# A change to a kernel

A Trainium2 kernel in raw Bass. Each change is traced through the code before it is run; then its result is given, and at the end why.

## The inputs

From the reference program:

~~~python
D_MODEL = 1024
BATCH = 1
SEQ = 256
DEPTH = 2
MEM_LEN = 256
CONV_DIM = 512
CONV_WIDTH = 3
MLA_HEADS = 8
QK_NOPE_DIM = 64
QK_ROPE_DIM = 32
V_HEAD_DIM = 64
Q_RANK = 384
KV_RANK = 256
ROPE_BASE = 10000.0
Q_BLOCK = 128
XATTN_HEADS = 4
XATTN_HEAD_DIM = D_MODEL // XATTN_HEADS
N_EXPERTS = 64
TOP_K = 8
N_GROUPS = 8
TOPK_GROUPS = 4
EXPERT_DIM = 256
SHARED_DIM = 256
ROUTE_SCALE = 2.5
LN_EPS = 1e-5
RMS_EPS = 1e-6
DEEPNORM_ALPHA = (2 * DEPTH) ** 0.25
DEEPNORM_BETA = (8 * DEPTH) ** -0.25
IN_SPLIT_SIZES = (CONV_DIM, CONV_DIM, CONV_DIM, Q_RANK, KV_RANK, QK_ROPE_DIM, D_MODEL, D_MODEL)
IN_DIM = 3 * CONV_DIM + Q_RANK + KV_RANK + QK_ROPE_DIM + 2 * D_MODEL
kernel_name = 'hybrid_conv_mla_memxattn_moe_deepnorm'
~~~

The reference program's inputs, by name, type and shape:

~~~text
x: float32 [1, 256, 1024]
mem: float32 [1, 256, 1024]
positions: int32 [1, 256]
w_in: float32 [2, 1024, 4256]
w_conv: float32 [2, 3, 1, 512]
w_conv_out: float32 [2, 512, 1024]
q_norm: float32 [2, 384]
w_uq: float32 [2, 384, 768]
kv_norm: float32 [2, 256]
w_uk: float32 [2, 256, 512]
w_uv: float32 [2, 256, 512]
w_attn_out: float32 [2, 512, 1024]
w_mix_out: float32 [2, 1024, 1024]
ln1_g: float32 [2, 1024]
ln1_b: float32 [2, 1024]
w_xq: float32 [2, 1024, 1024]
w_xk: float32 [2, 1024, 1024]
w_xv: float32 [2, 1024, 1024]
w_xo: float32 [2, 1024, 1024]
ln2_g: float32 [2, 1024]
ln2_b: float32 [2, 1024]
w_router: float32 [2, 1024, 64]
router_bias: float32 [2, 64]
w_gate: float32 [2, 64, 1024, 256]
w_up: float32 [2, 64, 1024, 256]
w_down: float32 [2, 64, 256, 1024]
ws_gate: float32 [2, 1024, 256]
ws_up: float32 [2, 1024, 256]
ws_down: float32 [2, 256, 1024]
ln3_g: float32 [2, 1024]
ln3_b: float32 [2, 1024]
~~~

## The kernel

This version passes the check below. Parts that the changes do not touch are left out, as marked.

~~~python
from contextlib import ExitStack
import numpy as np
import concourse.bass as bass
from concourse import mybir
ALU = mybir.AluOpType
ACT = mybir.ActivationFunctionType
AX_X = mybir.AxisListType.X
F32 = mybir.dt.float32
F32R = mybir.dt.float32r
I32 = mybir.dt.int32
P = 128
D_MODEL = 1024
SEQ = 256
DEPTH = 2
MEM_LEN = 256
CONV_DIM = 512
CONV_WIDTH = 3
HEADS = 8
NOPE = 64
ROPE = 32
HALF_ROPE = ROPE // 2
QK = NOPE + ROPE
V_DIM = 64
# ... lines 24 to 27 left out
X_DIM = D_MODEL // X_HEADS
EXPERTS = 64
TOP_K = 8
GROUPS = 8
TOP_GROUPS = 4
EXPERT_DIM = 256
# ... lines 34 to 36 left out
ALPHA = (2 * DEPTH) ** 0.25
MLA_SCALE = QK ** -0.5
X_SCALE = X_DIM ** -0.5
TT = SEQ // P
KC = D_MODEL // P
BANK = 512
SLOT = KC * BANK
RING = 6
UNITS = 8
# ... lines 46 to 53 stand in the diff
BODY_PAIRS = 2 * BATCH
BODIES = PAIRS // BODY_PAIRS
FIRST_BANKS = (3, 1, 2)
RING_USES = 3 * BODY_PAIRS // UNITS
PADDED = EXPERTS + 2 * BATCH
MASKED = -1e30
FAR = 1e4
TAKEN = 3e30
IN_B, IN_C, IN_H = 0, CONV_DIM, 2 * CONV_DIM
IN_Q = 3 * CONV_DIM
IN_KV = IN_Q + Q_RANK
# ... lines 65 to 72 left out
WORK = 4
# ... lines 74 to 78 left out
SETUP_USES = 1
BANK_USES = [len(range(b, n_jobs, WORK)) for b in range(WORK)]
def job(stage, i=0):
# ... lines 82 to 84 left out
LOADS = ["xk0", "cq", "ckv_uv", "c", "h", "b", "uq_uk", "ga0", "ga1", "gb0", "gb1", "conv_out", "attn_out",
         "mix0", "mix1", "xk1", "xq0", "xq1", "xv0", "xv1", "xo0", "xo1", "shared", "down_router"]
DENSE_USES = len(LOADS) // RING
# ... lines 88 to 97 left out
def build_trunk(nc, x, mem, positions, w_in, w_conv, w_conv_out, q_norm, w_uq, kv_norm, w_uk, w_uv,
                w_attn_out, w_mix_out, ln1_g, ln1_b, w_xq, w_xk, w_xv, w_xo, ln2_g, ln2_b,
                w_router, router_bias, w_gate, w_up, w_down, ws_gate, ws_up, ws_down, ln3_g, ln3_b, out):
    with ExitStack() as ctx:
        def sb(name, shape, dt=F32):
            return ctx.enter_context(nc.sbuf_tensor(name, shape, dt))
        def sem(name):
            return ctx.enter_context(nc.semaphore(name))
        ring = sb("ring", [P, RING, SLOT])
        memT = sb("memT", [P, KC, MEM_LEN])
# ... lines 108 to 113 left out
        ident_r = sb("ident_r", [P, P], F32R)
# ... lines 115 to 141 left out
        with (nc.sbuf_tensor("X", [P, TT, D_MODEL], F32) as X, nc.sbuf_tensor("XT", [P, KC, SEQ], F32) as XT,
              nc.sbuf_tensor("arena", [P, 20 * 1024], F32) as arena):
# ... lines 144 to 150 left out
        x_lo = sb("x_lo", [P, TT, D_MODEL], F32R)
        x_hi = sb("x_hi", [P, TT, D_MODEL], F32R)
        K = 1024
        KEYS = 2 * K
# ... lines 155 to 176 left out
        S = view(6 * K, HEADS, 3 * P)
# ... lines 178 to 185 left out
        xkT = arena[:, 0:KEYS].rearrange("p (c m) -> p c m", c=KC)
        xkT_own = view(2 * K, KC // 2, MEM_LEN)
        xV_ahead = arena[:, 0:K].rearrange("p (t d) -> p t d", t=TT)
# ... lines 189 to 218 left out
        unit = [ring[:, u, :] if u < RING else ahead[:, u - RING, :] for u in range(UNITS)] + [arena[:, 0:SLOT]]
# ... lines 220 to 226 left out
        work = [ctx.enter_context(nc.psum_tensor(f"work{b}", [P, BANK], F32)) for b in range(WORK)]
        moe_sum = [ctx.enter_context(nc.psum_tensor(f"moe_sum{b}", [P, BANK], F32)) for b in range(4)]
# ... lines 229 to 243 left out
        memory_filled = sem("memory_filled")
        memory_taken = sem("memory_taken")
        slot_loaded = [sem(f"slot_loaded{s}") for s in range(UNITS + 1)]
# ... lines 247 to 251 left out
        x_hi_ready = sem("x_hi_ready")
# ... lines 253 to 280 left out
        gated_ready = sem("gated_ready")
# ... lines 282 to 286 left out
        gather_ready = [sem("gather_ready_a"), sem("gather_ready_b")]
# ... lines 288 to 293 left out
        def alone(eng, s, value):
            eng.wait_ge(s, value)
            eng.sem_inc(passed, 1)
        def ordered(eng, s):
            n, last = [0], [None]
            def step(ins):
                n[0] += 1
                last[0] = (s, n[0])
                return ins.then_inc(s, 1)
            def tell(ins, semaphore, value):
                last[0] = (semaphore, value)
                return ins.then_inc(semaphore, 1)
# ... lines 306 to 308 left out
            def settle():
                if last[0]:
                    eng.wait_ge(*last[0])
# ... lines 312 to 317 left out
        def wait_filled(eng, l, stage, i=0):
            b, n = job(stage, i)
            eng.wait_ge(filled[b], l * BANK_USES[b] + n)
            return work[b]
        def wait_taken(eng, l, stage, count=None, first=0):
            last = {}
            for i in range(first, JOBS[stage] if count is None else first + count):
                b, n = job(stage, i)
                last[b] = n
            for b, n in last.items():
                eng.wait_ge(taken[b], l * BANK_USES[b] + n)
        def in_halves(q, j):
            return q < 3 if j == 0 else q >= BATCH if j is None else False
        def gathers_on(j):
            return j is not None and j < LONG_BODIES - 1
        def in_ring(l, n):
# ... lines 334 to 342 stand in the diff
            if j is None:
                return m % UNITS, m // UNITS + 1
            n = order_of(l, j, m)
            return in_ring(l, n), uses_of(l, n)
        def units_used(u, l, base, body, j):
            if u == UNITS:
                return l * (LONG_ENDS[0] // LONG)
            n = body * RING_USES - l if j is None else base * RING_USES
            return n + (l + 1) * DENSE_USES if u < RING else n + DEPTH
        def snap(eng, value):
# ... lines 353 to 364 stand in the diff
            m2 = mem.rearrange("o s d -> (o s) d")
            sp.sem_inc(slot_loaded[0], 16)
            for t in range(TT):
                sp.dma_start(mem_sb[:, t, :], m2[t * P:(t + 1) * P, :]).then_inc(mem_loaded[t], 16)
            x2 = x.rearrange("o s d -> (o s) d")
            by_feature = {"cq": (IN_Q, Q_RANK), "c": (IN_C, BANK), "h": (IN_H, BANK), "b": (IN_B, BANK),
                          "ga0": (IN_GA, BANK), "ga1": (IN_GA + BANK, BANK),
                          "gb0": (IN_GB, BANK), "gb1": (IN_GB + BANK, BANK)}
            square = {"xk": w_xk, "xq": w_xq, "xv": w_xv}
            def layer_of(w, l):
                return w[bass.ds(l, 1)].rearrange("o k n -> (o k) n")
            def sources(name, l, s):
                if name in by_feature or name[:-1] in square:
                    if name in by_feature:
                        at, n = by_feature[name]
                        w = layer_of(w_in, l)
                    else:
                        n = BANK if l == 0 or name[:-1] == "xq" else BANK // 2
                        at = n * int(name[-1])
                        w = layer_of(square[name[:-1]], l)
                    v = w[:, at:at + n].rearrange("(p k) n -> p k n", k=KC)
                    dst = chunks(s, KC, n)
# ... lines 387 to 395 left out
                if name in ("conv_out", "attn_out"):
                    w = layer_of(w_conv_out if name == "conv_out" else w_attn_out, l)
                    v = w.rearrange("(k p) n -> p k n", p=P)
                    dst = chunks(s, 4, D_MODEL)
                    return [(dst[:, 0:2], v[:, 0:2]), (dst[:, 2:4], v[:, 2:4])]
                if name in ("mix0", "mix1", "xo0", "xo1"):
                    at = BANK * int(name[-1])
                    w = layer_of(w_mix_out if name[:3] == "mix" else w_xo, l)
                    v = w[:, at:at + BANK].rearrange("(k p) n -> p k n", p=P)
                    dst = chunks(s, KC, BANK)
# ... lines 406 to 426 left out
            def load_ln(l, g, b, which):
                sp.wait_ge(ln_applied, l * 3 + which + 1)
                for j, w in ((0, g), (1, b)):
                    sp.dma_start(gb[:, j, :], w[bass.ds(l, 1)].rearrange("o d -> (o d)").partition_broadcast(P)
# ... lines 431 to 434 left out
            def wait_unit_read(m, pairs, halves):
                q, part = divmod(m - UNITS, 3)
                if part == 2:
                    alone(sp, down_filled[1], snap(sp, pairs + (q + 1)))
                else:
                    split = q >= 0 and in_halves(q, None)
# ... lines 441 to 453 stand in the diff
                    split = in_halves(q % BODY_PAIRS, q // BODY_PAIRS)
                    alone(sp, gate_up_done, snap(sp, (base + 1) * (2 * BODY_PAIRS) + (2 * q + (part if split else 1) + 1)))
            more, start = sp.alloc_register("sp_rounds"), sp.alloc_register("sp_start")
            base = 0
            for l in range(DEPTH):
                for n, name in enumerate(LOADS):
                    s = n % RING
                    if n < RING:
                        wait_unit_read(UNITS * RING_USES + s, base * BODY_PAIRS, base * (2 * BODY_PAIRS))
                    else:
                        wait_read(l, n - RING)
                    if name == "xq1":
                        load_ln(l, ln1_g, ln1_b, 0)
                    for i, (dst, src) in enumerate(sources(name, l, s)):
                        if l == 0 and n == 0 and i == 0:
                            sp.dma_start(dst, src).then_inc(first_half_loaded, 16)
                        else:
                            sp.dma_start(dst, src).then_inc(slot_loaded[s], 16)
                    if l == 0 and n == 0:
                        sp.dma_start(X[:, :, :], x2.rearrange("(t p) d -> p t d", p=P)).then_inc(x_loaded, 16)
                load_ln(l, ln2_g, ln2_b, 1)
                def load_unit(m, pair_first, j=None, experts=range(2)):
                    u, (q, part) = place_of(l, m, j)[0], divmod(m, 3)
                    for i in experts:
                        dst = unit[u][:, i * SLOT // 2:(i + 1) * SLOT // 2]
                        if part == 2:
                            dst = dst.rearrange("p (k n) -> p k n", k=2)
                            src = e_down[bass.ds(pair_first + i, 1)].rearrange("o p k d -> (o p) k d")
                        elif in_halves(q, j):
                            dst = dst.rearrange("p (e n) -> p e n", e=2)
                            src = (e_gate, e_up)[i][bass.ds(pair_first, 2), :, part * (KC // 2):(part + 1) * (KC // 2), :
                                                    ].rearrange("e p k f -> p e (k f)")
                        else:
                            dst = dst.rearrange("p (k n) -> p k n", k=KC)
                            src = (e_gate, e_up)[i][bass.ds(pair_first + part, 1)].rearrange("o p k f -> (o p) k f")
                        sp.dma_start(dst, src).then_inc(slot_loaded[u], 16)
                first = [l * EXPERTS + 2 * q for q in range(BODY_PAIRS)]
                for m in (0, 1):
                    wait_read(l, len(LOADS) - RING + m)
# ... lines 493 to 500 left out
                if l > 0:
                    b, n = job("xoT", X_HEADS - 1)
                    alone(sp, filled[b], l * BANK_USES[b] + n)
                    load_unit(UNITS, first[UNITS // 3], 0, (0,))
                for m in (2, 3):
                    wait_read(l, len(LOADS) - RING + m)
                    load_unit(m, first[m // 3], 0)
                load_unit(7, first[2], 0)
                alone(sp, ln_applied, l * 3 + 3)
                load_unit(UNITS, first[UNITS // 3], 0, (1,))
                for m in (4, 5):
                    wait_read(l, len(LOADS) - RING + m)
                    load_unit(m, first[m // 3], 0)
                def load_body(body, pair_firsts):
                    pairs, halves = snap(sp, (body + 1) * BODY_PAIRS), snap(sp, (body + 1) * (2 * BODY_PAIRS))
                    for m in range(UNITS * RING_USES):
# ... lines 517 to 523 stand in the diff
                    for half in range(2):
                        ks = slice(half * KC // 2, (half + 1) * KC // 2)
                        sp.dma_start(dst[:, ks], src[:, ks]).then_inc(slot_loaded[in_ring(l, n)], 16)
# ... lines 527 to 536 stand in the diff
                sp.reg_mov(start, LONG_BODIES)
                with sp.Fori(0, more) as r:
                    with sp.Fori(start, BODIES) as i:
                        load_body(sp.snap(base + r * BODIES + i), [sp.snap(n) for n in firsts(i)])
                    sp.reg_mov(start, 0)
                    alone(sp, routing_ready, l + 1)
                    sp.reg_load(more, rounds[0:1, bass.ds(l, 1)])
                alone(sp, down_filled[1], snap(sp, (base + LONG_BODIES + 1) * BODY_PAIRS))
                load_ln(l, ln3_g, ln3_b, 2)
                base = sp.value_load(bodies[0:1, l + 1:l + 2], min_val=BODIES * (l + 1), max_val=4 * BODIES * DEPTH)
            out_tiles = out.rearrange("o (t p) d -> p (o t) d", p=P)
            sp.wait_ge(layer_done, 1)
            sp.dma_start(out_tiles[:, 0, :], X[:, 0, :]).then_inc(out_stored, 16)
            for half in range(2):
                cols = slice(half * BANK, (half + 1) * BANK)
                sp.wait_ge(layer_done, half + 2)
                sp.dma_start(out_tiles[:, 1, cols], X[:, 1, cols]).then_inc(out_stored, 16)
            sp.wait_ge(out_stored, 48)
        @block.gpsimd
        def _(pool):
# ... lines 557 to 567 left out
            tell(pool.affine_select(out=ident[:, :], in_=ident[:, :], compare_op=ALU.not_equal, fill=1.0,
                                    base=0, pattern=[[-1, P]], channel_multiplier=1), ident_ready, 1)
            tell(pool.affine_select(out=earlier[:, :], in_=earlier[:, :], compare_op=ALU.is_ge, fill=1.0,
                                    base=0, pattern=[[-1, P]], channel_multiplier=1), consts_ready, 2)
# ... lines 572 to 578 left out
            def inverse_root(dst, src, ready):
                pool.tensor_tensor(dst, src, minus_half[:, :], ALU.pow).then_inc(ready, 1)
            for l in range(DEPTH):
# ... lines 582 to 591 left out
                for c in (0, 2):
                    m = mask[:, c * P:(c + 1) * P]
                    ins = pool.affine_select(out=m, in_=m, compare_op=ALU.is_ge, fill=MASKED,
                                             base=0, pattern=[[-1, P]], channel_multiplier=1)
                    if c == 0:
                        step(ins)
                    else:
                        ins.then_inc(mask_ready, 1)
# ... lines 600 to 602 left out
                def apply_norm(which, t):
# ... lines 604 to 606 left out
                    step(pool.tensor_tensor(X[:, t, :], XN[:, t, :], gb[:, 0, :], ALU.mult))
                    settle()
                    ins = pool.tensor_tensor(X[:, t, :], X[:, t, :], gb[:, 1, :], ALU.add)
                    if t == TT - 1:
                        ins.then_inc(ln_applied, 1)
                    elif which == 1:
                        ins.then_inc(first_applied, 1)
                    else:
                        step(ins)
                for which in range(2):
                    for t in range(TT):
                        root(which, t)
# ... lines 619 to 625 stand in the diff
                if l < DEPTH - 1:
                    for t in range(TT):
                        apply_norm(2, t)
                restart()
        @block.tensor
        def _(pe):
            seen = {}
            def wait_stages(l, *stages):
                last = {}
                for stage in stages:
                    for i in range(JOBS[stage]):
                        b, n = job(stage, i)
                        last[b] = max(n, last.get(b, 0))
# ... lines 639 to 648 left out
            def close_job(mm, stage, i=0):
                mm.then_inc(filled[job(stage, i)[0]], 1)
            def wait_load(uses, name):
                n = LOADS.index(name)
                pe.wait_ge(slot_loaded[n % RING], snap(pe, (uses + (n // RING + 1)) * 32))
                return n % RING
            def accumulate(dst, pairs, arrived=None):
                for k, (a, b) in enumerate(pairs):
                    if arrived:
                        arrived(k)
                    mm = pe.matmul(dst, a, b, start=(k == 0), stop=(k == len(pairs) - 1))
                return mm
            def wait_job(l, stage, i):
                bank, n = job(stage, i)
                if n > seen.get(bank, -1):
                    pe.wait_ge(taken[bank], l * BANK_USES[bank] + n)
# ... lines 665 to 675 left out
            pe.sem_inc(gate_up_done, 2 * BODY_PAIRS)
            pe.sem_inc(down_filled[1], BODY_PAIRS)
            for u in range(RING, UNITS):
                pe.sem_inc(slot_loaded[u], 32 * DEPTH)
# ... lines 680 to 727 left out
            for l in range(DEPTH):
# ... lines 729 to 848 left out
                if l > 0:
                    pe.wait_ge(memory_taken, 2 * AHEAD_UNITS * l)
# ... lines 851 to 861 left out
                def transpose_probs(h):
                    pe.wait_ge(xprobs_ready, l * X_HEADS + (h + 1))
                    w = open_job(l, "xpT", h)
                    for m in range(2):
                        for t in range(TT):
                            at = t * MEM_LEN + m * P
# ... lines 868 to 901 left out
                def share(t, w, part):
                    weights = chunks(slot, KC, EXPERT_DIM, (part // 2) * SLOT // 2)
                    cols = slice((part % 2) * P, (part % 2 + 1) * P)
# ... lines 905 to 933 left out
                    for c in range(2):
                        mm = add_shared(t, half, c)
                mm.then_inc(shared_down, 1)
                def gather(c, bank):
                    dst = work[bank][:, :].rearrange("p (k t s) -> p k t s", t=TT, s=SLOTS)
# ... lines 939 to 945 stand in the diff
                    for k in range(BATCH):
                        mm = pe.transpose(work[bank][:, k * P:(k + 1) * P],
                                          sel_gate[:, k, :, :, :].rearrange("p e t s -> p (e t s)"), ident[:, :])
                    mm.then_inc(gated_filled, 1)
                for b in range(WORK):
                    last = SETUP_USES + max(n for n in range(n_jobs) if n % WORK == b) // WORK + 1
                    if last > seen.get(b, -1):
                        pe.wait_ge(taken[b], l * BANK_USES[b] + last)
                        seen[b] = last
                pe.wait_ge(ident_r_ready, 1)
                pe.wait_ge(x_split_ready, l * TT + TT)
                def gather_first(batch, between=None):
                    pe.wait_ge(sel_ready, snap(pe, batch + (l + 1)))
                    for c in range(KC):
# ... lines 960 to 977 stand in the diff
                        for q, half in order:
                            rows = slice(q * SLOTS, (q + 1) * SLOTS)
                            mm = pe.matmul(moe_sum[2 * (q % TT) + half][:, :], selT[rows, b, k, :],
                                           part[rows, half * BANK:(half + 1) * BANK],
                                           start=False, stop=False, skip_group_check=True)
                    return mm
                def scatter_straight(b, k, pairs):
                    for half in range(2):
                        pe.wait_ge(hi_ready[half], pairs)
                        pe.wait_ge(lo_ready[half], pairs)
                    scatter(b, k, ((0, 0), (1, 0), (2, 1), (3, 1))).then_inc(straight_done, 1)
# ... lines 989 to 995 stand in the diff
                    selections = snap(pe, body * 2 + l)
                    if j is None:
                        pe.wait_ge(gather_ready[0], snap(pe, batch * (KC // 2)))
                        pe.wait_ge(gated_ready, batch)
                        def finish_last():
                            scatter_straight(1, BATCH - 1, pairs)
                            scatter_crossed(1, BATCH - 1, pairs)
                        gather_first(batch, finish_last)
                    for q in range(BODY_PAIRS):
# ... lines 1005 to 1007 left out
                        def wait_unit(m):
                            u, n = place_of(l, m, j)
                            pe.wait_ge(slot_loaded[u], loaded[(u >= RING) + (u >= UNITS)] + 32 * n)
                            return unit[u]
                        halves = in_halves(q, j)
                        arrived = [wait_unit(3 * q + i) for i in range(1 if halves else 2)]
                        for c in range(KC):
                            if halves and c == KC // 2:
                                arrived.append(wait_unit(3 * q + 1))
                            if k == 0:
                                pe.wait_ge(gather_ready[c % 2], (batch + b) * (KC // 2) + (c // 2 + 1))
                            for e in range(2):
# ... lines 1020 to 1024 left out
                                rows = slice(e * TT * SLOTS, (e + 1) * TT * SLOTS)
# ... lines 1026 to 1030 left out
                        if scatters:
                            if k == 1:
                                pe.wait_ge(selT_ready, batch + (b + 1))
                            scatter_straight((b - (k == 0)) % 2, (k - 1) % BATCH, pairs + q)
                        if early:
                            if k == 0:
                                pe.wait_ge(sel_ready, selections + (b + 2))
                            pe.wait_ge(gather_ready[0], (batch + (b + 1)) * (KC // 2) + k)
                            if k == 3:
# ... lines 1040 to 1045 stand in the diff
                        mm.then_inc(hidT_filled, 1)
                        if scatters:
                            scatter_crossed((b - (k == 0)) % 2, (k - 1) % BATCH, pairs + q)
                        pe.wait_ge(hidT_ready, pairs + (q + 1))
                        wd_unit = wait_unit(3 * q + 2)
                        for half in range(2):
                            w = work[1 + half]
                            if half == 1 and early:
                                pe.wait_ge(gather_ready[1], (batch + (b + 1)) * (KC // 2) + (k + 1))
                            for c in range(2):
                                for e in range(2):
                                    rows = slice(e * TT * SLOTS, (e + 1) * TT * SLOTS)
                                    wd = wd_unit.rearrange("p (e k n) -> p e k n", e=2, k=2)
                                    mm = pe.matmul(w[rows, :], hidT[:, c, rows], wd[:, e, c, half * BANK:(half + 1) * BANK],
                                                   start=(c == 0), stop=(c == 1))
                            mm.then_inc(down_filled[half], 1)
                        if k == 2 and early:
                            pe.wait_ge(sel_gate_ready, selections + (b + 2))
                            pe.wait_ge(gather_ready[0], (batch + (b + 1)) * (KC // 2) + (k + 1))
# ... lines 1065 to 1097 stand in the diff
                with pe.Fori(0, more) as r:
                    with pe.Fori(start, BODIES) as i:
                        expert_body(pe.snap(base + r * BODIES + i))
                    pe.reg_mov(start, 0)
                    alone(pe, routing_ready, l + 1)
                    pe.reg_load(more, rounds[0:1, bass.ds(l, 1)])
                done = pe.value_load(bodies[0:1, l + 1:l + 2], min_val=BODIES * (l + 1), max_val=4 * BODIES * DEPTH)
                scatter_straight(1, BATCH - 1, done * BODY_PAIRS)
                scatter_crossed(1, BATCH - 1, done * BODY_PAIRS)
        @block.scalar
        def _(act):
# ... lines 1109 to 1124 left out
            def norm_transposed(l, stage, which):
                for i in (0, 2):
                    w = wait_filled(act, l, stage, i)
                    for c in range(2):
                        k = PAR_LN + 2 * which * KC + 2 * i + c
                        ins = act.activation(XT[:, 2 * i + c, :], w[:, c * SEQ:(c + 1) * SEQ], ACT.Identity,
# ... lines 1131 to 1134 left out
            def tile_transposed(l, stage, which, t):
                w = wait_filled(act, l, stage, 2 * t)
                for c in range(KC // 2):
                    k = PAR_LN + 2 * which * KC + c
                    ins = act.activation(XT[:, c, t * P:(t + 1) * P], w[:, c * P:(c + 1) * P], ACT.Identity,
# ... lines 1140 to 1154 left out
            def take_xk(l, half):
                for i in range(2):
# ... lines 1157 to 1160 left out
                    at = 4 * half + 2 * i
# ... lines 1162 to 1165 left out
            for l in range(DEPTH):
                base = done
# ... lines 1168 to 1201 left out
                def exps(g):
                    act.wait_ge(max_ready, l * 2 + (g + 1))
                    for h in range(4 * g, 4 * g + 4):
                        for t, cols in ((0, slice(0, P)), (1, slice(P, 3 * P))):
                            ins = act.activation(S[:, h, cols], S[:, h, cols], ACT.Exp, scale=MLA_SCALE,
                                                 bias=row_max[:, h, t:t + 1], accum_out=row_sum[:, h, t:t + 1])
                    ins.then_inc(exp_ready, 1)
# ... lines 1209 to 1230 left out
                for h in range(X_HEADS):
                    act.wait_ge(xmax_ready, l * X_HEADS + (h + 1))
                    w = wait_filled(act, l, "xscores", h)
                    for t in range(TT):
                        cols = slice(t * MEM_LEN, (t + 1) * MEM_LEN)
                        ins = act.activation(xS[:, h, cols], w[:, cols], ACT.Exp, scale=X_SCALE,
                                             bias=row_max[:, h, t:t + 1], accum_out=row_sum[:, h, t:t + 1])
                    take(ins, l, "xscores", h)
                for i in range(4):
                    w = wait_filled(act, l, "xv", i)
                    n = BANK if l == 0 else BANK // 2
                    take(act.copy(xV[:, i % 2, (i // 2) * n:(i // 2 + 1) * n], w[:, 0:n]), l, "xv", i)
                for h in range(0, X_HEADS, 2):
                    w = wait_filled(act, l, "xpT", h)
                    take(act.copy(xpT[:, h, :, :], w[:, :].rearrange("p (m t) -> p m t", m=2)), l, "xpT", h)
# ... lines 1246 to 1252 stand in the diff
                act.wait_ge(first_applied, l + 1)
                round_input(0)
                tile_transposed(l, "xT2", 1, 1)
                w = wait_filled(act, l, "router")
                take(act.activation(score, w[:, 0:TT * P].rearrange("p (t e) -> p t e", t=TT)[:, :, 0:EXPERTS], ACT.Sigmoid),
# ... lines 1258 to 1265 left out
                def take_gather(b, c, bank, count):
                    act.wait_ge(gather_filled[c % 2], count)
                    act.copy(gathered(b, c), work[bank][:, :].rearrange("p (k n) -> p k n", k=BATCH)
                             ).then_inc(gather_ready[c % 2], 1)
                def take_gated(bank, count):
                    act.wait_ge(gated_filled, count)
                    act.copy(gated, work[bank][:, :].rearrange("p (k t) -> p k t", k=BATCH)).then_inc(gated_ready, 1)
                def gather_first(batch):
                    for c in range(0, KC, 2):
                        take_gather(0, c, FIRST_BANKS[c % 3], snap(act, batch * (KC // 2) + (c // 2 + 1)))
                        if c == 0:
# ... lines 1277 to 1282 stand in the diff
                    batch = snap(act, body * 2)
                    if j is None:
                        gather_first(batch)
                    for q in range(BODY_PAIRS):
                        b, k = q // BATCH, q % BATCH
                        early = b == 0 or gathers_on(j)
                        act.wait_ge(gate_up_done, halves + 2 * (BODY_PAIRS + q + 1))
                        if k == 3 and early:
                            act.wait_ge(selT_ready, batch + (b + 2))
                            act.wait_ge(slot_gate_ready, batch + (b + 2))
                        act.activation(hid, work[0][:, 0:EXPERT_DIM], ACT.Silu).then_inc(silu_ready, 1)
# ... lines 1294 to 1299 stand in the diff
                                     ).then_inc(hi_ready[half], 1)
                        if k == 2 and early:
                            take_gated(3, batch + (b + 2))
# ... lines 1303 to 1318 stand in the diff
                with act.Fori(0, more) as r:
                    with act.Fori(start, BODIES) as i:
                        expert_body(act.snap(base + r * BODIES + i), None)
                    act.reg_mov(start, 0)
                    alone(act, routing_ready, l + 1)
                    act.reg_load(more, rounds[0:1, bass.ds(l, 1)])
                done = act.value_load(bodies[0:1, l + 1:l + 2], min_val=BODIES * (l + 1), max_val=4 * BODIES * DEPTH)
                normalize(l, 2, range(TT) if l < DEPTH - 1 else (1,))
                restart()
        @block.vector
        def _(dve):
# ... lines 1330 to 1338 left out
            dve.tensor_copy(ident_r[:, :], ident[:, :]).then_inc(ident_r_ready, 1)
# ... lines 1340 to 1342 left out
            for t in range(TT):
                for half in range(2):
                    cols = slice(half * BANK, (half + 1) * BANK)
                    dve.tensor_copy(XN[:, t, cols], X[:, t, cols]).then_inc(norm_ready[half], 1)
# ... lines 1347 to 1369 left out
            def add_and_normalize(l, stage, which, between=None):
# ... lines 1371 to 1376 left out
                for t in range(TT):
                    for half in range(2):
                        if between and t == 1 and half == 1:
                            between()
                        cols = slice(half * BANK, (half + 1) * BANK)
# ... lines 1382 to 1408 left out
                for half in range(2):
                    cols = slice(half * BANK, (half + 1) * BANK)
# ... lines 1411 to 1448 left out
            for l in range(DEPTH):
# ... lines 1450 to 1604 left out
                def share(t):
                    dve.wait_ge(shared_act_ready, l * TT + (t + 1))
                    w = wait_filled(dve, l, "shared", t)
                    cols = slice(t * P, (t + 1) * P)
# ... lines 1609 to 1613 left out
                for t in range(TT):
# ... lines 1615 to 1617 left out
                    rows = slice(t * GROUPS, (t + 1) * GROUPS)
# ... lines 1619 to 1664 left out
                def take_gated(b, count):
                    dve.wait_ge(gated_ready, count)
                    dve.tensor_scalar(selT[:, b, :, :], gated, 0.0, None, ALU.is_gt).then_inc(selT_ready, 1)
                    dve.tensor_reduce(slot_gate[:, b, :], gated, AX_X, ALU.add).then_inc(slot_gate_ready, 1)
                def take_gather(b, c, bank, count):
                    dve.wait_ge(gather_filled[1], count)
                    dve.tensor_copy(gathered(b, c), work[bank][:, :].rearrange("p (k n) -> p k n", k=BATCH)
                                    ).then_inc(gather_ready[1], 1)
                settle()
                build_sel(slice(0, 2 * BATCH))
                build_gated(slice(0, 2 * BATCH), snap(dve, base * 2 + (l + 1)))
                def gather_first(batch):
                    for c in range(1, KC, 2):
                        take_gather(0, c, FIRST_BANKS[c % 3], snap(dve, batch * (KC // 2) + (c // 2 + 1)))
                        if c == 1:
                            take_gated(0, snap(dve, batch + 1))
                gather_first(snap(dve, base * 2))
                then(dve.tensor_scalar(busiest[:, 1:2], busiest[:, 0:1], float(SLOTS), 1.0, ALU.is_gt, ALU.add))
                for n in range(2, P // SLOTS):
                    then(dve.tensor_scalar(busiest[:, 2:3], busiest[:, 0:1], float(n * SLOTS), None, ALU.is_gt))
                    then(dve.tensor_tensor(busiest[:, 1:2], busiest[:, 1:2], busiest[:, 2:3], ALU.add))
                step(dve.tensor_copy(rounds[:, l:l + 1], busiest[0:1, 1:2]))
# ... lines 1687 to 1691 left out
                def expert_body(body, i, j):
                    pairs = snap(dve, body * BODY_PAIRS)
                    batch = snap(dve, body * 2)
# ... lines 1695 to 1700 left out
                    for q in range(BODY_PAIRS):
                        b, k = q // BATCH, q % BATCH
                        early = b == 0 or gathers_on(j)
                        if k == 0:
                            dve.wait_ge(gather_filled[1], (batch + (b + 1)) * (KC // 2))
                            build_sel(upcoming[b])
                            dve.wait_ge(slot_gate_ready, batch + (b + 1))
                        dve.wait_ge(silu_ready, pairs + (q + 1))
# ... lines 1709 to 1711 left out
                        dve.wait_ge(hidT_filled, pairs + (q + 1))
# ... lines 1713 to 1716 left out
                        for half in range(2):
                            cols = slice(half * BANK, (half + 1) * BANK)
                            dve.wait_ge(hi_ready[half], pairs + (q + 1))
# ... lines 1720 to 1728 left out
                with dve.Fori(0, more) as r:
# ... lines 1730 to 1732 left out
                    dve.wait_ge(sel_gate_ready, (base + (r + 1) * BODIES) * 2 + (l + 1))
# ... lines 1734 to 1738 left out
                dve.wait_ge(scattered, done * BODY_PAIRS)
# ... lines 1740 to 1744 left out
def kernel(**inputs):
# ... lines 1746 to 1751 left out
    for name in _INS:
        a = _np.ascontiguousarray(inputs[name])
        arrays[f"in_{name}"] = a
        args.append(nc.dram_tensor(f"in_{name}", a.shape, _mybir.dt.from_np(a.dtype), kind="ExternalInput").ap())
    args.append(nc.dram_tensor("out_0", inputs["x"].shape, _mybir.dt.float32, kind="ExternalOutput").ap())
# ... lines 1757 to 1759 left out
~~~

## The check

Each version is built for the chip and then run in the instruction-level simulator with its race detector on. The run must end, and the outputs must be finite and agree with the reference within bounds. A version can fail by a data race, a semaphore race, a deadlock, NaN or inf, wrong values, a read of memory that it has not written, or a refusal by the build. The simulator fills memory that was never written with NaN and refuses most reads of bytes that still belong to an earlier tile.

## Change 1, to the kernel above

~~~diff
--- before.py
+++ after.py
@@ -46,8 +46,9 @@
 LONG = UNITS + 1
 LONG_BODIES = 3
 LONG_ENDS = (26, 72)
-AHEAD_AT = 2
-AHEAD_UNITS = 2
+AHEAD_BODY = LONG_BODIES - 1
+AHEAD_ORDER = (62, 69)
+AHEAD_UNITS = len(AHEAD_ORDER)
 SLOTS = 32
 PAIRS = EXPERTS // 2
 BATCH = 4
@@ -334,9 +335,12 @@
             return n % LONG if n < LONG_ENDS[l] else (n - LONG_ENDS[l]) % UNITS
         def order_of(l, j, m):
             n = j * 3 * BODY_PAIRS + m
-            return n + AHEAD_UNITS if l < DEPTH - 1 and j >= AHEAD_AT else n
-        def ahead_order(i):
-            return AHEAD_AT * 3 * BODY_PAIRS + i
+            if l < DEPTH - 1:
+                for at in AHEAD_ORDER:
+                    n += n >= at
+            return n
+        def unit_at(l, n):
+            return n - sum(at < n for at in AHEAD_ORDER) if l < DEPTH - 1 else n
         def uses_of(l, n):
             return sum(in_ring(l, i) == in_ring(l, n) for i in range(n + 1))
         def place_of(l, m, j):
@@ -353,12 +357,6 @@
             return value if isinstance(value, int) else eng.snap(value)
         def chunks(slot, k, n, at=0):
             return ring[:, slot, at:at + k * n].rearrange("p (k n) -> p k n", k=k)
-        def in_chunks(x, t):
-            return x[:, t, :].rearrange("p (q c) -> p c q", c=KC)
-        def in_rows(x, t):
-            return x[:, t, :].rearrange("p (c q) -> p q c", c=KC)
-        def by_chunk(x, t):
-            return x[:, t, :].rearrange("p (c q) -> p c q", c=KC)
         block = ctx.enter_context(nc.Block())
         @block.sync
         def _(sp):
@@ -441,13 +439,10 @@
                     alone(sp, gate_up_done, snap(sp, halves + (2 * q + (part if split else 1) + 1)))
             def wait_place_read(l, n, base):
                 last = max(i for i in range(n) if in_ring(l, i) == in_ring(l, n))
-                for i in range(AHEAD_UNITS):
-                    if l < DEPTH - 1 and last == ahead_order(i):
-                        alone(sp, memory_filled, 2 * i + 2)
-                        return
-                if l < DEPTH - 1 and last > ahead_order(0):
-                    last -= AHEAD_UNITS
-                q, part = divmod(last, 3)
+                if l < DEPTH - 1 and last in AHEAD_ORDER:
+                    alone(sp, memory_filled, 2 * AHEAD_ORDER.index(last) + 2)
+                    return
+                q, part = divmod(unit_at(l, last), 3)
                 if part == 2:
                     alone(sp, down_filled[1], snap(sp, (base + 1) * BODY_PAIRS + (q + 1)))
                 else:
@@ -517,7 +512,7 @@
                         wait_unit_read(m, pairs, halves)
                         load_unit(m, pair_firsts[m // 3])
                 def load_ahead(i, w):
-                    n = ahead_order(i)
+                    n = AHEAD_ORDER[i]
                     wait_place_read(l, n, base)
                     dst = unit[in_ring(l, n)].rearrange("p (k n) -> p k n", k=KC)
                     src = layer_of(w, l + 1)[:, BANK:2 * BANK].rearrange("(p k) n -> p k n", k=KC)
@@ -527,10 +522,10 @@
                 def firsts(i):
                     return [l * EXPERTS + i * (2 * BODY_PAIRS) + 2 * q for q in range(BODY_PAIRS)]
                 for j in range(LONG_BODIES):
-                    if j == AHEAD_AT and l < DEPTH - 1:
-                        load_ahead(0, w_xk)
-                        load_ahead(1, w_xv)
                     for m in range(0 if j else LONG, UNITS * RING_USES):
+                        if l < DEPTH - 1 and order_of(l, j, m) - 1 in AHEAD_ORDER:
+                            i = AHEAD_ORDER.index(order_of(l, j, m) - 1)
+                            load_ahead(i, (w_xk, w_xv)[i])
                         wait_place_read(l, order_of(l, j, m), base)
                         load_unit(m, firsts(j)[m // 3], j)
                 sp.reg_mov(more, 1)
@@ -619,7 +614,7 @@
                         apply_norm(which, t)
                 for t in range(TT):
                     pool.wait_ge(x_hi_ready, l * TT + (t + 1))
-                    pool.tensor_tensor(by_chunk(x_lo, t), in_chunks(X, t), by_chunk(x_hi, t).bitcast(F32),
+                    pool.tensor_tensor(x_lo[:, t, :], X[:, t, :], x_hi[:, t, :].bitcast(F32),
                                        ALU.subtract).then_inc(x_split_ready, 1)
                 for t in range(TT):
                     root(2, t)
@@ -939,7 +934,7 @@
                     for t in range(TT):
                         src = sel[:, :, :, t, :].rearrange("p k e s -> p (k e) s")
                         for part in (x_hi, x_lo):
-                            mm = pe.matmul(dst[:, :, t, :], part[:, t, c * P:(c + 1) * P], src,
+                            mm = pe.matmul(dst[:, :, t, :], part[:, t, c::KC], src,
                                            start=(part is x_hi), stop=(part is x_lo))
                     mm.then_inc(gather_filled[c % 2], 1)
                 def transpose_gated(bank):
@@ -960,18 +955,17 @@
                         if c >= 3:
                             pe.wait_ge(gather_ready[(c - 3) % 2], snap(pe, batch * (KC // 2) + ((c - 3) // 2 + 1)))
                         gather(c, FIRST_BANKS[c % 3])
-                        if c == 0 and between:
-                            between()
                         if c == 1:
                             pe.wait_ge(sel_gate_ready, snap(pe, batch + (l + 1)))
                             transpose_gated(0)
+                        if c == 3 and between:
+                            between()
                     pe.wait_ge(gated_ready, snap(pe, batch + 1))
                 gather_first(snap(pe, base * 2))
                 def add_input(i):
                     t, half = i // 2, i % 2
                     for part in (x_hi, x_lo):
-                        rows = in_rows(part, t)[:, half * (BANK // KC):(half + 1) * (BANK // KC), :]
-                        pe.matmul(moe_sum[i][:, :].rearrange("p (q c) -> p q c", c=KC), ident_r[:, :], rows,
+                        pe.matmul(moe_sum[i][:, :], ident_r[:, :], part[:, t, half * BANK:(half + 1) * BANK],
                                   start=False, stop=False, skip_group_check=True)
                 def scatter(b, k, order):
                     for part in (out_hi, out_lo):
@@ -989,7 +983,27 @@
                 def scatter_crossed(b, k, pairs):
                     pe.wait_ge(straight_done, pairs)
                     scatter(b, k, ((2, 0), (3, 0), (0, 1), (1, 1))).then_inc(scattered, 1)
+                def memory_ahead(job):
+                    i, part = job // 2, job % 2
+                    u, n = in_ring(l, AHEAD_ORDER[i]), uses_of(l, AHEAD_ORDER[i])
+                    pe.wait_ge(slot_loaded[u], ((DENSE_USES if u < RING else DEPTH) + n) * 32)
+                    weights = unit[u].rearrange("p (k n) -> p k n", k=KC)
+                    if job:
+                        pe.wait_ge(memory_taken, job)
+                    else:
+                        pe.wait_ge(gather_ready[0], ((AHEAD_BODY + 1) * 2) * (KC // 2))
+                    if i == 0:
+                        for m in range(2):
+                            cols = slice((2 * part + m) * P, (2 * part + m + 1) * P)
+                            mm = accumulate(work[3][:, m * SEQ:(m + 1) * SEQ],
+                                            [(weights[:, c, cols], memT[:, c, :]) for c in range(KC)])
+                    else:
+                        mm = accumulate(work[3][:, :], [(memT[:, c, part * P:(part + 1) * P], weights[:, c, :])
+                                                        for c in range(KC)])
+                    mm.then_inc(memory_filled, 1)
                 def expert_body(body, j=None):
+                    if j is None and l < DEPTH - 1:
+                        pe.wait_ge(memory_taken, 2 * AHEAD_UNITS)
                     loaded = [snap(pe, units_used(u, l, base, body, j) * 32) for u in (0, RING, UNITS)]
                     pairs = snap(pe, body * BODY_PAIRS)
                     batch = snap(pe, body * 2)
@@ -1040,6 +1054,8 @@
                                 pe.wait_ge(gated_ready, batch + (b + 2))
                             gather(2 * k, 3)
                             gather(2 * k + 1, 2)
+                        if l < DEPTH - 1 and j == AHEAD_BODY and b == 1:
+                            memory_ahead(k)
                         pe.wait_ge(hid_ready, pairs + (q + 1))
                         for c in range(2):
                             mm = pe.transpose(work[0][:, c * P:(c + 1) * P], hid[:, c::2], ident[:, :])
@@ -1065,33 +1081,7 @@
                             transpose_gated(3)
                         if j == 0 and q >= BODY_PAIRS - 4:
                             add_input(q - (BODY_PAIRS - 4))
-                def memory_ahead():
-                    weights = []
-                    for i in range(AHEAD_UNITS):
-                        u, n = in_ring(l, ahead_order(i)), uses_of(l, ahead_order(i))
-                        credit = DENSE_USES if u < RING else DEPTH
-                        pe.wait_ge(slot_loaded[u], (credit + n) * 32)
-                        weights.append(unit[u].rearrange("p (k n) -> p k n", k=KC))
-                        for part in range(2):
-                            bank = (0, 3)[part]
-                            if i == 0 and bank == 3:
-                                pe.wait_ge(gather_ready[0], (base + AHEAD_AT) * 2 * (KC // 2) + KC // 2)
-                            if i == 1:
-                                pe.wait_ge(memory_taken, part + 1)
-                            if i == 0:
-                                for m in range(2):
-                                    cols = slice((2 * part + m) * P, (2 * part + m + 1) * P)
-                                    mm = accumulate(work[bank][:, m * SEQ:(m + 1) * SEQ],
-                                                    [(weights[0][:, c, cols], memT[:, c, :]) for c in range(KC)])
-                            else:
-                                mm = accumulate(work[bank][:, :],
-                                                [(memT[:, c, part * P:(part + 1) * P], weights[1][:, c, :])
-                                                 for c in range(KC)])
-                            mm.then_inc(memory_filled, 1)
-                    pe.wait_ge(memory_taken, 2 * AHEAD_UNITS)
                 for j in range(LONG_BODIES):
-                    if j == AHEAD_AT and l < DEPTH - 1:
-                        memory_ahead()
                     expert_body(snap(pe, base + j), j)
                 pe.reg_mov(more, 1)
                 pe.reg_mov(start, LONG_BODIES)
@@ -1246,7 +1236,7 @@
                     w = wait_filled(act, l, "xoT", h)
                     take(act.copy(xoT[:, 2 * h:2 * h + 2, :], w[:, :].rearrange("p (m t) -> p m t", m=2)), l, "xoT", h)
                 def round_input(t):
-                    act.copy(by_chunk(x_hi, t), in_chunks(X, t)).then_inc(x_hi_ready, 1)
+                    act.copy(x_hi[:, t, :], X[:, t, :]).then_inc(x_hi_ready, 1)
                 normalize(l, 1, (0,))
                 tile_transposed(l, "xT2", 1, 0)
                 normalize(l, 1, (1,))
@@ -1277,6 +1267,14 @@
                             take_gated(0, snap(act, batch + 1))
                     act.wait_ge(selT_ready, snap(act, batch + 1))
                     act.wait_ge(slot_gate_ready, snap(act, batch + 1))
+                def take_memory(i):
+                    act.wait_ge(memory_filled, i + 1)
+                    if i < 2:
+                        ins = act.copy(xkT[:, KC // 2 + 2 * i:KC // 2 + 2 * i + 2, :],
+                                       work[3][:, :].rearrange("p (m t) -> p m t", m=2))
+                    else:
+                        ins = act.copy(xV_ahead[:, i - 2, :], work[3][:, :])
+                    ins.then_inc(memory_taken, 1)
                 def expert_body(body, j):
                     pairs = snap(act, body * BODY_PAIRS)
                     halves = snap(act, body * (2 * BODY_PAIRS))
@@ -1294,6 +1292,8 @@
                         if early:
                             for i in range(2):
                                 take_gather(1 - b, 2 * k + i, 3 - i, (batch + (b + 1)) * (KC // 2) + (k + 1))
+                        if l < DEPTH - 1 and j == AHEAD_BODY and b == 1:
+                            take_memory(k)
                         for half in range(2):
                             act.wait_ge(down_filled[half], pairs + (q + 1 + BODY_PAIRS * half))
                             act.copy(out_hi[:, half * BANK:(half + 1) * BANK], work[1 + half][:, :]
@@ -1303,16 +1303,6 @@
                 gather_first(snap(act, base * 2))
                 with act.Fori(0, LONG_BODIES - 1) as i:
                     expert_body(act.snap(base + i), 0)
-                if l < DEPTH - 1:
-                    for i in range(2 * AHEAD_UNITS):
-                        act.wait_ge(memory_filled, i + 1)
-                        w = work[(0, 3)[i % 2]][:, :]
-                        if i < 2:
-                            ins = act.copy(xkT[:, KC // 2 + 2 * i:KC // 2 + 2 * i + 2, :],
-                                           w.rearrange("p (m t) -> p m t", m=2))
-                        else:
-                            ins = act.copy(xV_ahead[:, i - 2, :], w)
-                        ins.then_inc(memory_taken, 1)
                 expert_body(snap(act, base + (LONG_BODIES - 1)), LONG_BODIES - 1)
                 act.reg_mov(more, 1)
                 act.reg_mov(start, LONG_BODIES)
~~~

### Trace

1. The diff in order.
 - Constants: `AHEAD_AT = 2` becomes `AHEAD_ORDER = (62, 69)`, with `AHEAD_BODY = 2`.
 - `order_of` and `unit_at`: numbering of expert units in the long bodies.
 - Removal of `in_chunks`, `in_rows`, `by_chunk`.
 - `wait_place_read`: waits on `memory_filled`, `down_filled[1]`, `gate_up_done`.
 - `load_ahead`: its target places and its moment in the SP stream.
 - Pool `x_lo`, ACT `x_hi`, PE `gather` and `add_input`: layout of the split input.
 - `gather_first`: `between()` moves from after c=0 to after c=3 (banks 3, 1, 2).
 - `memory_ahead(job)`: one job per pair in body 2, second half, all in `work[3]`.
 - `take_memory` on ACT in the same pairs. `memory_taken` wait at the start of a `j is None` body.

2. Layout. Formerly `x_hi` held feature q*8+c at position c*128+q, and the gather took a contiguous run. Now it is natural order with `part[:, t, c::KC]`, 128 columns c, c+8, and so on: the same features. `add_input` read rows back into natural order and now reads them directly. The stepped operand stays inside its partition row, in free dimensions only. This closes on `x_hi[:, t, :], X[:, t, :]` matching `c::KC`.

3. Numbers. `BATCH = 4`, so `BODY_PAIRS = 8`, `BODIES = 4`, `RING_USES = 3`; a body has 24 units. For l=0, `in_ring` is n%9 below 26, then (n-26)%8. In body 2, m=0 gives order 48, m=13 gives 61, m=14 gives 63, m=19 gives 68, m=20 gives 70, m=23 gives 73. Orders 62 and 69 are free for the ahead loads. The total of 74 orders is as before: places 0 to 7 get 3+6=9 uses each, place 8 gets two. `units_used` still holds.

4. Ahead loads: does PE wait on the right counts? Order 62 has place 36%8=4; its uses are 4, 13, 22, 30, 38, 46, 54, 62, so n=8. Order 69 has place 43%8=3, n=9. `DENSE_USES = 4`, so the waits are 12*32=384 and 13*32=416, each load adding 32. SP calls `load_ahead` just before m=14 and m=20. The counts agree.

5. Could the new jobs deadlock? Order 62 waits on the previous use, 54 = m=6, pair 2. Order 69 waits on 61 = m=13, pair 4. Order 70 (m=20, needed in pair 6) waits `memory_filled` 2, produced by job 1 in pair 5. Job 2, in pair 6, needs order 69, which SP issues before 70. ACT takes job k before its `down_filled` wait, and PE issues job k before the down matmuls. No cycle.

6. `work[3]` in those pairs: in body 2 `early` is false for b=1, so no gather uses bank 3. Job 0 waits `gather_ready[0]` >= 6*4=24: the first gather gives 4, bodies 0 and 1 give 16, body 2's first half gives 4. Reached after ACT's last copy out of bank 3. Later jobs wait `memory_taken`. Closed by `pe.wait_ge(memory_taken, job)`.

7. Who protects the places when the next body is loaded? After the long bodies SP enters `Fori(start, BODIES)` with i=3, whose load uses place m%8 and `wait_unit_read(m, pairs, halves)`. That function takes `divmod(m - UNITS, 3)`, assuming place m held unit m+16 of the preceding body. Before the change the last eight orders, 66 to 73, were units m=16 to 23, so the assumption held. Now order 66, place (66-26)%8=0, is m=17; 67 is m=18; 68 is m=19; 69, place 3, is the ahead weight; 70 to 73 are m=20 to 23.

8. Place 0 traced. For m=0 of body 3: q=-3, part=1, `halves` = 4*16=64, so SP waits `gate_up_done` >= 64-6+2=60. With the credit of 16 that is 44 = 32+12: gate and up of body 2, pair 5. Yet place 0 holds m=17, the down weights of pair 5, read through `wd_unit = wait_unit(3 * q + 2)` after `hidT_ready`, later than the gate and up matmuls. The DMA `load_unit(0, ...)` into `unit[0]` has no wait on `down_filled` for pair 5.

9. Does an earlier SP wait cover it? SP's preceding load, order 73, has last=65, `unit_at` 64, m=16, pair 5 part 1: it waits `gate_up_done` 16+42+2=60, the same value. Order 72 waits on unit 63, pair 5 part 0, also gate and up. Order 71 waits on unit 62, down of pair 4. Order 70 waits `memory_filled` 2, a job issued before pair 5's down matmuls. Nothing orders the DMA write of `unit[0]` after those matmuls' reads. A write-after-read race.

10. m=1: q=-3, part 2, SP waits down of pair 5, but place 1 holds m=18, gate and up weights of pair 6's first expert, not yet necessarily read. m=3: q=-2, part 1, waits gate and up of pair 6, but place 3 holds the `w_xv` half read by jobs 2 and 3, in pairs 6 and 7. The new `memory_taken` wait sits on PE and holds back no DMA of SP. Places 2 and 4 come out safe: m=2 waits gate and up of pair 6 and holds m=19; m=4 waits down of pair 6 and holds m=20.

11. `gather_first` with `between`: for a `j is None` body, the old code called `scatter_straight` after c=0, which waits `hi_ready` and `lo_ready` of the last pair before the gather c=1 wrote bank 1. Now c=1 and c=2 are written to `FIRST_BANKS` 1 and 2 first. These hold the down outputs of pair 7, `work[1 + half]`, which ACT copies to `out_hi`; the DVE lines that signal `lo_ready` are left out. What precedes c=1: `gather_ready[0]` >= `batch * (KC // 2)`, `gated_ready` >= batch, `sel_ready` >= batch+l+1. For body 3, l=0, `sel_ready` >= 7 is the build made by `build_sel(upcoming[1])` at pair 4 of body 2, before pair 7. `memory_taken` 4 comes from `take_memory(3)`, which ACT runs before it waits for pair 7's `down_filled`.

12. So the gather c=1 matmul, with `start` on `x_hi`, can write bank 1 while ACT still reads pair 7's result from it. The Trainium skill's PSUM page says TensorE writing and ScalarE reading one bank and quadrant together raise a collision, and that a semaphore must guard the bank. This second race exists in both layers.

13. Weighing. Steps 2 to 6 close. Steps 8 to 10 leave unordered DMA writes over weights still to be read in layer 0; steps 11 and 12 leave PSUM banks 1 and 2 rewritten without an ordering wait. The `unit[0]` overwrite is met first, as SP issues it right after pair 5's gate and up matmuls; the bank fault follows at the start of body 3. No count is short, so the run is not stopped earlier by a hang. The forecast is a data race.

Verdict before the run: it fails with a data race (chance of passing: 3 in 100).

### Result

The version failed with a data race.

~~~text
RaceCondition: Single-core race (core 0)
WRITE(ring) without proper synchronization with prior op READ(ring) which is PE instruction #2022, but this WRITE is only synchronized with PE instructions through #2011. The current op is SDMA packets on HWDGE queue of SP (qSPDynamicHW) engines 0,1,2,3,4,5,6,7,8,9,10,11,12,13,14,15 (#203 on engine 0).
Prior Instruction I-4306 :  PE Matmult wait:S[slot_loaded0]>=416 out=[dt.float32@work1_set:[[512, 64], [1, 512]]] in=[dt.float32@ring_set:[[24576, 128], [1, 512]], dt.float32@hidden_set+256:[[512, 128], [1, 64]]] start_tensor_calc=True stop_tensor_calc=False tile_size=(128, 64) tile_position=(0, 0) 
Current Instruction I-484 :  SP DMACopy out=[dt.float32@ring_set:[[24576, 128], [1, 2048]], R64[SP_bcreg0_lo:SP_bcreg0_hi]] in=[dt.float32@in_w_gate_set:R[SP_tmp_482][[2048, 128], [1, 2048]], R64[SP_bcreg0_lo:SP_bcreg0_hi]] queue=qSPDynamicHW mode=Copy oob_is_err=True cce_op=AluOpType.bypass single_packet=False ant_dge_precooked=True  update:S[slot_loaded0]+=16
~~~

## Trying a fix

Step 8 found it: the unfinished read waits `slot_loaded0` >= 416, so it takes order 66's down weights, and SP's `w_gate` copy overwrites them. Both ahead orders must precede 66; then orders 66 to 73 are units 16 to 23 again. Step 12's early `gather` needs mending too.

~~~diff
--- before.py
+++ after.py
@@ -48,5 +48,5 @@
 LONG_ENDS = (26, 72)
 AHEAD_BODY = LONG_BODIES - 1
-AHEAD_ORDER = (62, 69)
+AHEAD_ORDER = (62, 65)
 AHEAD_UNITS = len(AHEAD_ORDER)
 SLOTS = 32
@@ -956,9 +956,9 @@
                             pe.wait_ge(gather_ready[(c - 3) % 2], snap(pe, batch * (KC // 2) + ((c - 3) // 2 + 1)))
                         gather(c, FIRST_BANKS[c % 3])
+                        if c == 0 and between:
+                            between()
                         if c == 1:
                             pe.wait_ge(sel_gate_ready, snap(pe, batch + (l + 1)))
                             transpose_gated(0)
-                        if c == 3 and between:
-                            between()
                     pe.wait_ge(gated_ready, snap(pe, batch + 1))
                 gather_first(snap(pe, base * 2))
~~~

Order 65 has place 7 and precedes m=16, so `wait_unit_read` again names the true last reader of every place. Order 73 now waits `memory_filled` 4; job 3 comes before pair 7's `wait_unit` for those down weights, and orders 71 and 72 are issued earlier, so no cycle appears. Place totals stay nine. `between` again waits `hi_ready` and `lo_ready` before bank 1 is rewritten. The left-out lines remain the main risk. Chance of passing: 88 in 100.

The patched version passed the check.

The run confirms that the two mends together pass the check; the patched version was not run on a chip. The order change cures the DMA fault. "Both ahead orders must precede 66" holds only while `wait_unit_read` keeps its formula, which is the other place to mend. "Every place" fits layer 0; in layer 1 each place u from 0 to 7 last held m=15+u, one unit before the one that `wait_unit_read` assumes, so its wait is met only after that place's last reader and is safe. Given up: order 73 cannot load before job 3 in pair 7, and `between` is early again. That hunk is not proven alone.

## Why change 1 failed

A DMA may overwrite a place that PE reads only after a wait that is met no earlier than the place's last read: on that reader's semaphore, or on one that is ordered after it. The Trainium skill's DMA page adds that DMA engines do not wait on semaphores, so the wait has to be on the issuing sequencer. Before the change `AHEAD_AT` kept orders 66 to 73 free of ahead loads, so the formula fitted.

A chip can be harmed: no semaphore holds the DMA, so gate bytes may replace down weights before they are read (not run).

The trace in hindsight. The forecast was right, and steps 8 and 9 decided it: both hold. Step 13 is loose in saying that SP issues the overwrite right after pair 5's gate and up matmuls: by step 9, SP has also waited `memory_filled` 2, which is met later in pair 5. The failing run stops at place 0, so places 1 and 3 of step 10 did not show; their arithmetic holds, and moving the second ahead order below 66 covers both. The bank race of steps 11 and 12 did not show either; step 11 notes that the DVE lines behind `lo_ready` are left out, but the ACT read suffices. The patched version does not have it, since `between()` with its `hi_ready` and `lo_ready` waits again precedes the first write to banks 1 and 2.

To carry over. When units are renumbered over reused buffer places, recompute for each place which unit it last held at every hand-over to code with its own formula, here from `wait_place_read` to `wait_unit_read`, and check that the wait names that unit's last reader or something ordered after it.
